# Shortening the tail of the last expert tile, and reordering the post-mixer and pre-FFN normalisation between the Vector and Scalar engines

A Trainium2 kernel in raw Bass, reviewed for correctness before it was run.

## The reference

~~~python
import jax, jax.numpy as jnp
from jax import lax
import numpy as np
D_MODEL = 1024
BATCH = 1
SEQ = 512
DEPTH = 1
CTX_LEN = 256
GRID_W = 64
D_SSD = 1024
SSD_HEAD_DIM = 64
SSD_HEADS = D_SSD // SSD_HEAD_DIM
SSD_GROUPS = 4
SSD_HPG = SSD_HEADS // SSD_GROUPS
SSD_STATE = 128
SSD_CONV = 5
SSD_CHUNK = 128
D_CONV = 1024
SC_WIDTH = 3
D_MIX = D_SSD + D_CONV
XBC_DIM = D_SSD + 2 * SSD_GROUPS * SSD_STATE
IN_COLS = D_SSD + XBC_DIM + 2 * SSD_HEADS + 3 * D_CONV
PEER_HEADS = 8
PEER_N_KEYS = 128
PEER_N_EXPERTS = PEER_N_KEYS * PEER_N_KEYS
PEER_TOPK = 16
PEER_QUERY_DIM = 256
PEER_HALF = PEER_QUERY_DIM // 2
PEER_BLOCK = 128
N_MOD = 6
EPS = 1e-6
kernel_name = "hymba_ssd_shortconv_peer_prefix_block"
def rmsnorm(x, g):
    xf = x.astype(jnp.float32)
    y = xf * lax.rsqrt(jnp.mean(xf * xf, axis=-1, keepdims=True) + EPS)
    return y.astype(x.dtype) * g
def modulate(x, shift, scale):
    return x * (1 + scale) + shift
def dwconv_centred(u, w):
    K = w.shape[0]
    p = K // 2
    L = u.shape[-2]
    up = jnp.pad(u, [(0, 0)] * (u.ndim - 2) + [(p, p), (0, 0)])
    out = up[..., 0:L, :] * w[0]
    for k in range(1, K):
        out = out + up[..., k:k + L, :] * w[k]
    return out
def conv_rows(u, w):
    b, L, C = u.shape
    rows = L // GRID_W
    return dwconv_centred(u.reshape(b, rows, GRID_W, C), w).reshape(b, L, C)
def split_proj(proj):
    o = 0
    z = proj[..., o:o + D_SSD]; o += D_SSD
    xbc = proj[..., o:o + XBC_DIM]; o += XBC_DIM
    dt = proj[..., o:o + 2 * SSD_HEADS]; o += 2 * SSD_HEADS
    g_b = proj[..., o:o + D_CONV]; o += D_CONV
    g_c = proj[..., o:o + D_CONV]; o += D_CONV
    v = proj[..., o:o + D_CONV]
    return z, xbc, dt, g_b, g_c, v
def ssd_chunk_scan(xdt, a, bm, cm, h0):
    b, L, G, R, P = xdt.shape
    N = bm.shape[-1]
    Q = SSD_CHUNK
    nc = L // Q
    xdt = xdt.reshape(b, nc, Q, G, R, P)
    a = a.reshape(b, nc, Q, G, R)
    bm = bm.reshape(b, nc, Q, G, N)
    cm = cm.reshape(b, nc, Q, G, N)
    acs = jnp.cumsum(a, axis=2)
    lower = jnp.tril(jnp.ones((Q, Q), bool))[:, :, None, None]
    seg = acs[:, :, :, None] - acs[:, :, None, :]
    decay = jnp.exp(jnp.where(lower, seg, -jnp.inf))
    cb = jnp.einsum('bclgn,bcsgn->bclsg', cm, bm)
    y_diag = jnp.einsum('bclsg,bclsgr,bcsgrp->bclgrp', cb, decay, xdt)
    to_end = jnp.exp(acs[:, :, -1:] - acs)
    states = jnp.einsum('bclgn,bclgr,bclgrp->bcgrpn', bm, to_end, xdt)
    chunk_decay = jnp.exp(acs[:, :, -1])
    def step(h, inp):
        st, dec = inp
        return h * dec[..., None, None] + st, h
    h_final, h_enter = lax.scan(step, h0, (jnp.moveaxis(states, 1, 0), jnp.moveaxis(chunk_decay, 1, 0)))
    h_enter = jnp.moveaxis(h_enter, 0, 1)
    y_off = jnp.einsum('bclgn,bcgrpn,bclgr->bclgrp', cm, h_enter, jnp.exp(acs))
    return (y_diag + y_off).reshape(b, L, G, R, P), h_final
def ssd_prepare(xbc, dt_raw, conv_fn, conv_w, conv_b, dt_bias, a_log):
    xbc = jax.nn.silu(conv_fn(xbc, conv_w) + conv_b).astype(jnp.float32)
    b, L, _ = xbc.shape
    gn = SSD_GROUPS * SSD_STATE
    xs = xbc[..., :D_SSD].reshape(b, L, SSD_GROUPS, SSD_HPG, SSD_HEAD_DIM)
    bm = xbc[..., D_SSD:D_SSD + gn].reshape(b, L, SSD_GROUPS, SSD_STATE)
    cm = xbc[..., D_SSD + gn:].reshape(b, L, SSD_GROUPS, SSD_STATE)
    dt = jax.nn.softplus(dt_raw.astype(jnp.float32).reshape(b, L, 2, SSD_HEADS) + dt_bias.astype(jnp.float32))
    dt = dt.reshape(b, L, 2, SSD_GROUPS, SSD_HPG)
    a = dt * (-jnp.exp(a_log.astype(jnp.float32))).reshape(2, SSD_GROUPS, SSD_HPG)
    return xs, bm, cm, dt, a
def ssd_direction(xs, bm, cm, dt, a, h0, reverse):
    xdt = xs * dt[..., None]
    if reverse:
        xdt, a, bm, cm = jnp.flip(xdt, 1), jnp.flip(a, 1), jnp.flip(bm, 1), jnp.flip(cm, 1)
    y, h = ssd_chunk_scan(xdt, a, bm, cm, h0)
    if reverse:
        y = jnp.flip(y, 1)
    return y, h
def ssd_bidirectional(xs, bm, cm, dt, a, h0_fwd, h0_bwd):
    y_f, h_f = ssd_direction(xs, bm, cm, dt[:, :, 0], a[:, :, 0], h0_fwd, False)
    y_b, h_b = ssd_direction(xs, bm, cm, dt[:, :, 1], a[:, :, 1], h0_bwd, True)
    return y_f + y_b, h_f, h_b
def ssd_output(y, xs, z, d_skip, norm_g):
    b, L = y.shape[:2]
    y = y + d_skip.astype(jnp.float32).reshape(SSD_GROUPS, SSD_HPG)[..., None] * xs
    y = y.reshape(b, L, D_SSD) * jax.nn.silu(z.astype(jnp.float32))
    yg = y.reshape(b, L, SSD_GROUPS, D_SSD // SSD_GROUPS)
    yg = yg * lax.rsqrt(jnp.mean(yg * yg, axis=-1, keepdims=True) + EPS)
    return yg.reshape(b, L, D_SSD).astype(z.dtype) * norm_g
def shortconv_branch(g_b, g_c, v, conv_fn, w, norm_g):
    return rmsnorm(g_b * conv_fn(g_c * v, w), norm_g)
def token_mixer(h_lat, h_ctx, w_in, ssd_conv_w, ssd_conv_b, dt_bias, a_log, d_skip, ssd_norm_g,
                sc_conv_w, sc_norm_g, w_out, with_ctx_out):
    b = h_lat.shape[0]
    z_l, xbc_l, dt_l, gb_l, gc_l, v_l = split_proj(h_lat @ w_in)
    z_c, xbc_c, dt_c, gb_c, gc_c, v_c = split_proj(h_ctx @ w_in)
    xs_c, bm_c, cm_c, dtd_c, a_c = ssd_prepare(xbc_c, dt_c, dwconv_centred, ssd_conv_w, ssd_conv_b, dt_bias, a_log)
    h0 = jnp.zeros((b, SSD_GROUPS, SSD_HPG, SSD_HEAD_DIM, SSD_STATE), jnp.float32)
    y_c, hc_f, hc_b = ssd_bidirectional(xs_c, bm_c, cm_c, dtd_c, a_c, h0, h0)
    xs_l, bm_l, cm_l, dtd_l, a_l = ssd_prepare(xbc_l, dt_l, conv_rows, ssd_conv_w, ssd_conv_b, dt_bias, a_log)
    y_l, _, _ = ssd_bidirectional(xs_l, bm_l, cm_l, dtd_l, a_l, hc_f, hc_b)
    out_l = jnp.concatenate([ssd_output(y_l, xs_l, z_l, d_skip, ssd_norm_g),
                             shortconv_branch(gb_l, gc_l, v_l, conv_rows, sc_conv_w, sc_norm_g)], axis=-1) @ w_out
    out_c = None
    if with_ctx_out:
        out_c = jnp.concatenate([ssd_output(y_c, xs_c, z_c, d_skip, ssd_norm_g),
                                 shortconv_branch(gb_c, gc_c, v_c, dwconv_centred, sc_conv_w, sc_norm_g)], axis=-1) @ w_out
    return out_l, out_c
def peer(h, w_q, keys, u_tab, v_tab):
    b, L, D = h.shape
    tok = h.reshape(-1, PEER_BLOCK, D)
    def block(xb):
        T = xb.shape[0]
        q = (xb @ w_q).reshape(T, PEER_HEADS, 2, PEER_HALF)
        s = jnp.einsum('thpd,hpnd->thpn', q, keys).astype(jnp.float32)
        sv, si = lax.top_k(s, PEER_TOPK)
        cand = (sv[:, :, 0, :, None] + sv[:, :, 1, None, :]).reshape(T, PEER_HEADS, PEER_TOPK * PEER_TOPK)
        cv, ci = lax.top_k(cand, PEER_TOPK)
        i1 = jnp.take_along_axis(si[:, :, 0], ci // PEER_TOPK, axis=-1)
        i2 = jnp.take_along_axis(si[:, :, 1], ci % PEER_TOPK, axis=-1)
        eid = i1 * PEER_N_KEYS + i2
        g = jax.nn.softmax(cv, axis=-1).astype(xb.dtype)
        u = jnp.take(u_tab, eid, axis=0)
        act = jax.nn.gelu(jnp.einsum('thkd,td->thk', u, xb))
        return jnp.einsum('thk,thkd->td', g * act, jnp.take(v_tab, eid, axis=0))
    return lax.map(block, tok).reshape(b, L, D)
def setup_inputs(seed: int = 0) -> dict:
    key = jax.random.key(seed)
    ks = jax.random.split(key, 24)
    nrm = lambda k, shape, s: jax.random.normal(k, shape, jnp.float32) * s
    gain = lambda k, n: 1.0 + nrm(k, (DEPTH, n), 0.05)
    u = jax.random.uniform(ks[10], (DEPTH, 2, SSD_HEADS), jnp.float32)
    dt0 = jnp.exp(u * (np.log(0.1) - np.log(0.001)) + np.log(0.001)).astype(jnp.float32)
    dt_bias = dt0 + jnp.log(-jnp.expm1(-dt0))
    a_log = jnp.log(jax.random.uniform(ks[11], (DEPTH, 2, SSD_HEADS), jnp.float32, 1.0, 16.0))
    return {
        'x': nrm(ks[0], (BATCH, SEQ, D_MODEL), 1.0),
        'c': nrm(ks[1], (BATCH, D_MODEL), 1.0),
        'ctx': nrm(ks[2], (BATCH, CTX_LEN, D_MODEL), 1.0),
        'c_ctx': nrm(ks[3], (D_MODEL,), 1.0),
        'w_ada': nrm(ks[4], (DEPTH, D_MODEL, N_MOD * D_MODEL), 0.5 * D_MODEL ** -0.5),
        'b_ada': nrm(ks[5], (DEPTH, N_MOD * D_MODEL), 0.02),
        'g_pre_mix': gain(ks[6], D_MODEL),
        'g_post_mix': gain(ks[7], D_MODEL),
        'g_pre_ffn': gain(ks[8], D_MODEL),
        'g_post_ffn': gain(ks[9], D_MODEL),
        'w_in': nrm(ks[12], (DEPTH, D_MODEL, IN_COLS), D_MODEL ** -0.5),
        'ssd_conv_w': nrm(ks[13], (DEPTH, SSD_CONV, XBC_DIM), SSD_CONV ** -0.5),
        'ssd_conv_b': nrm(ks[14], (DEPTH, XBC_DIM), 0.02),
        'ssd_dt_bias': dt_bias,
        'ssd_a_log': a_log,
        'ssd_d': 1.0 + nrm(ks[15], (DEPTH, SSD_HEADS), 0.1),
        'ssd_norm_g': gain(ks[16], D_SSD),
        'sc_conv_w': nrm(ks[17], (DEPTH, SC_WIDTH, D_CONV), SC_WIDTH ** -0.5),
        'sc_norm_g': gain(ks[18], D_CONV),
        'w_out': nrm(ks[19], (DEPTH, D_MIX, D_MODEL), D_MIX ** -0.5),
        'peer_w_q': nrm(ks[20], (DEPTH, D_MODEL, PEER_HEADS * PEER_QUERY_DIM), D_MODEL ** -0.5),
        'peer_keys': nrm(ks[21], (DEPTH, PEER_HEADS, 2, PEER_N_KEYS, PEER_HALF), PEER_HALF ** -0.5),
        'peer_u': nrm(ks[22], (DEPTH, PEER_N_EXPERTS, D_MODEL), D_MODEL ** -0.5),
        'peer_v': nrm(ks[23], (DEPTH, PEER_N_EXPERTS, D_MODEL), D_MODEL ** -0.5),
    }
def reference(x, c, ctx, c_ctx, w_ada, b_ada, g_pre_mix, g_post_mix, g_pre_ffn, g_post_ffn,
              w_in, ssd_conv_w, ssd_conv_b, ssd_dt_bias, ssd_a_log, ssd_d, ssd_norm_g,
              sc_conv_w, sc_norm_g, w_out, peer_w_q, peer_keys, peer_u, peer_v):
    x_lat, x_ctx = x, ctx
    for layer in range(DEPTH):
        last = layer == DEPTH - 1
        mod_l = (jax.nn.silu(c) @ w_ada[layer] + b_ada[layer])[:, None, :]
        mod_c = jax.nn.silu(c_ctx) @ w_ada[layer] + b_ada[layer]
        sh1_l, sc1_l, gt1_l, sh2_l, sc2_l, gt2_l = jnp.split(mod_l, N_MOD, axis=-1)
        sh1_c, sc1_c, gt1_c, sh2_c, sc2_c, gt2_c = jnp.split(mod_c, N_MOD, axis=-1)
        h_l = modulate(rmsnorm(x_lat, g_pre_mix[layer]), sh1_l, sc1_l)
        h_c = modulate(rmsnorm(x_ctx, g_pre_mix[layer]), sh1_c, sc1_c)
        mix_l, mix_c = token_mixer(h_l, h_c, w_in[layer], ssd_conv_w[layer], ssd_conv_b[layer],
                                   ssd_dt_bias[layer], ssd_a_log[layer], ssd_d[layer], ssd_norm_g[layer],
                                   sc_conv_w[layer], sc_norm_g[layer], w_out[layer], not last)
        x_lat = x_lat + gt1_l * rmsnorm(mix_l, g_post_mix[layer])
        h2_l = modulate(rmsnorm(x_lat, g_pre_ffn[layer]), sh2_l, sc2_l)
        x_lat = x_lat + gt2_l * rmsnorm(peer(h2_l, peer_w_q[layer], peer_keys[layer], peer_u[layer], peer_v[layer]),
                                        g_post_ffn[layer])
        if not last:
            x_ctx = x_ctx + gt1_c * rmsnorm(mix_c, g_post_mix[layer])
            h2_c = modulate(rmsnorm(x_ctx, g_pre_ffn[layer]), sh2_c, sc2_c)
            x_ctx = x_ctx + gt2_c * rmsnorm(peer(h2_c, peer_w_q[layer], peer_keys[layer], peer_u[layer], peer_v[layer]),
                                            g_post_ffn[layer])
    return x_lat
_drawn_inputs = setup_inputs
def setup_inputs(seed=0):
    import zlib
    import numpy as np
    out = dict(_drawn_inputs(seed))
    spreads = {}
    factors = {'g_post_ffn': 3.797}
    for name, (base, spread) in spreads.items():
        noise = np.random.default_rng([zlib.crc32(name.encode()), seed]).standard_normal(out[name].shape)
        drawn = base * np.exp(spread * noise) if base else spread * noise
        out[name] = __import__('jax').numpy.asarray(drawn.astype(out[name].dtype))
    for name, factor in factors.items():
        out[name] = (out[name] * factor).astype(out[name].dtype)
    return out
~~~

## The kernel before

This version passed the check below.

Parts that the change does not touch are left out, as marked.

~~~python
from collections import deque
from contextlib import ExitStack
import concourse.bass as bass
from concourse import mybir
F32 = mybir.dt.float32
U32 = mybir.dt.uint32
ALU = mybir.AluOpType
ACT = mybir.ActivationFunctionType
AX = mybir.AxisListType.X
P = 128
EPS = 1e-6
KB = 256
CONV_K, SC_K = 5, 3
TOP = 16
NBANK = 8
GRID = 64
TINY = -3.0e38
def build(nc, x, ctx_in, rows_a, rows_b, w_ada, w_in, w_dt, conv_w, dt_bias, a_log, d_skip, w_out, w_q, keys,
          uv_tab, out):
    SEQ, D = x.shape[1], x.shape[2]
    CTX = ctx_in.shape[1]
    KD = D // P
    LT, CT = SEQ // P, CTX // P
    NT = LT + CT
    HEADS = dt_bias.shape[2]
    XBC = conv_w.shape[2]
    NXB = XBC // P
    NX = D // P
    NG = (NXB - NX) // 2
    HPG = HEADS // NG
    HD = D // HEADS
    GW = HPG * HD
    NCTX = NX + NG
    NQ, NKEYS = keys.shape[1], keys.shape[2]
    PH = NQ // 2
    NE = PH * TOP
    WCOL = 256
    T_XBC = D // WCOL
    T_GB = T_XBC + XBC // WCOL
    T_GC, T_V = T_GB + D // WCOL, T_GB + 2 * D // WCOL
    WRING = 4
    NA = LT // 2
    HS = NA * P
    halves = (range(NA), range(NA, LT))
    SETUP = ["rowsA", ("ada1", 0), "rowsB", ("hT", 0), ("hT", 1), ("ada1", 1), ("ada1T", 0), ("hT", 2), ("hT", 3),
# ... lines 46 to 63 left out
    NXST = 3
    SCHED = [("x", k) for k in range(NXST)]
# ... lines 66 to 117 left out
    NPK = LT * NE
    NBT = NPK // 2
    BT = NE // 2
    BP = TOP
    QB = NQ // 4
    units = [(2 * tp + i, 2 * qh + k) for tp in range(2) for qh in range(QB // 2) for i in range(2) for k in range(2)]
    assert len(set(units)) == LT * QB
    NUA = len(units) // 2
# ... lines 126 to 161 left out
    for n, (kind, ct) in enumerate(projs):
        product(8 + n, ("proj", n))
        p = late_pair(8 + n)
        if kind == "v":
            dve_side[p + 1].append(("conv", ct))
        elif kind == "gb":
            dve_side[p + 1].append(("gate", ct))
            act_side[p + 2].append(("sq", ct))
# ... lines 170 to 175 left out
    for i in range(16):
        product(s + i, ("wo", i // 4, i // 2 % 2, i % 2))
        if i == 1:
            p = late_pair(s + i)
# ... lines 180 to 183 left out
        if i % 4 == 3:
            dve_side[late_pair(s + i) + 2].append(("mix", i // 4))
    p = late_pair(s + 15) + 3
    act_side[p].append(("n1", NA))
    act_side[p].append(("n1", NA + 1))
    act_side[90].append(("rows",))
    both_pairs = set()
    for i, (kind, m) in enumerate((kind, m) for kind in ("n2", "n4") for m in halves[1]):
        for n in range(2):
            at_pair = p + 1 + 2 * i + n + (kind == "n4")
            dve_side[at_pair].append((kind, m, n))
            both_pairs.add(at_pair)
    act_side[p + 2].append(("n3", NA))
    act_side[p + 4].append(("n3", NA + 1))
    p += 10
    for i, m in enumerate(halves[1]):
        pe_side[p + i].append(("h2T", m))
        act_side[p + i + 1].append(("h2T", m))
    p += 2
    for n, u in enumerate(units[NUA:]):
        query_unit(u, p + 6 * n)
    def by_pe(n):
        return n % 2 == 1 or n // 2 in both_pairs
    pe_rows, dve_rows = [0], [0]
    for n in range(NPK):
        pe_rows.append(pe_rows[-1] + by_pe(n))
        dve_rows.append(dve_rows[-1] + (not by_pe(n)))
    SLOTS = 6
    S_ROWS, S_QT, S_SCUR, S_H2, S_X1, S_W0, S_W1 = range(SLOTS, SLOTS + 7)
    slot_comes = {24: S_ROWS, 68: S_QT, 100: S_SCUR, 216: S_ROWS, 276: S_H2, 282: S_X1, 302: S_W0, 308: S_W1}
    slot_goes = {170: S_ROWS, 200: S_QT}
    slot_of, slot_uses, prior_row, slots_at, last_before = [], [], [], [], {}
    order, last_row, uses = deque(range(SLOTS)), {}, {}
    for n in range(NPK):
        if n in slot_comes:
            order.appendleft(slot_comes[n])
        if n in slot_goes:
            order.remove(slot_goes[n])
# ... lines 222 to 233 left out
    def rows_in_turn(first, side):
        seq = list(first)
        for j in range(NBT):
            if j and j % BT == 0:
                seq.append(("vs", j // BT - 1))
            seq.append(("pk", j))
            seq += side[j]
            if j in rank_done:
                seq.append(("rank", rank_done[j]))
            if j in norm_due:
                seq.append(("norm", norm_due[j]))
            if j >= BT and j % BT in (0, 1, 3, 4):
                seq.append(("fin", j // BT - 1, (0, 1, 3, 4).index(j % BT)))
        return seq + [("vs", LT - 1)] + [("fin", LT - 1, n) for n in range(4)]
    RANK_PIECES = 40
# ... lines 249 to 256 left out
    PE_SEQ = rows_in_turn(first_unit + [("wa", 1, 0, 0, i) for i in range(2)] + [("wa", 1, 1, part, i) for part in (1, 0) for i in range(2)],
                          pe_side)
    ACT_SEQ = rows_in_turn(first_unit + [("rank", 0), ("wad", 1, 1), ("rank", 1)], act_side)
    DVE_SEQ = rows_in_turn([("rank", 0), ("norm", 0), ("wad", 1, 0), ("rank", 1), ("norm", 1)], dve_side)
# ... lines 261 to 288 left out
    with ExitStack() as stack:
        def sb(name, shape, dt=F32):
            return stack.enter_context(nc.sbuf_tensor(name, shape, dt))
        def sem(name):
            return stack.enter_context(nc.semaphore(name))
# ... lines 294 to 342 left out
        row_scratch = nc.dram_tensor("row_scratch", (4 * KD, P), F32).ap()
# ... lines 344 to 349 left out
        NGS = len(gslot)
# ... lines 351 to 353 left out
        NDG = 4
# ... lines 355 to 358 left out
        A_CW, A_CB, A_NG, A_SG, A_C = 0, 80, 96, 104, 112
        B_SW, B_GPM, B_GQM, B_GPF, B_GQF, B_BA = 0, 24, 32, 40, 48, 56
# ... lines 361 to 367 left out
        SM = [P, 2, NT, HEADS]
        NSM = 2 * NT * HEADS
# ... lines 370 to 395 left out
        bank = [stack.enter_context(nc.psum_tensor(f"bank{i}", [P, 512], F32)) for i in range(NBANK)]
# ... lines 397 to 466 left out
        def row_done(eng, n):
            if by_pe(n):
                eng.wait_ge(s_peused, pe_rows[n + 1])
            else:
                eng.wait_ge(s_vadd, dve_rows[n + 1])
        def row_u(n):
            return gslot[slot_of[n]][:, 0:D]
        def row_v(n):
            return gslot[slot_of[n]][:, D:2 * D]
        loads, users = [], []
# ... lines 477 to 487 left out
        def mixer_loads(half):
# ... lines 489 to 496 left out
            if half == 0:
                for part in (1, 0):
                    for i in range(2):
                        add_load(w_out, part * (D // WCOL) + i, ("wa", 1, 0, part))
                return
            for n in range(D // WCOL):
                for part in range(2):
                    add_load(w_out, part * (D // WCOL) + n, ("wo", n, part, half))
        def query_loads(half):
            wq_0[half] = len(loads)
            for n in range(2 * QB):
                last = [u for u in units if u[1] == n // 2 and u[0] in halves[half]][-1]
                add_load(w_q, n, ("q", *last))
        mixer_loads(0)
# ... lines 511 to 515 left out
        def _(sp):
            sp.dma_start(rowA, rows_a).then_inc(s_rows, 16)
            for n, (w, j) in enumerate(loads):
                if n == wq_0[0]:
                    await_filled(sp, ("ob", LT - 1, 1))
                    for part in (1, 0):
                        for i in range(2):
                            slot = 2 * (1 - part) + i
                            sp.dma_start(wod[slot].rearrange("p k n -> p (k n)"),
                                         w_out[part * (D // WCOL) + 2 + i]).then_inc(s_wod[slot], 16)
                if n == wq_0[1]:
                    await_filled(sp, ("ss", 1))
                    sp.dma_start(x1[1], x[0, HS:SEQ].rearrange("(m p) d -> p m d", p=P)).then_inc(s_x1B, 16)
                for m in {2: (0, 1), 3: (2, 3), 4: (4, 5)}.get(n, ()):
                    src = x[0, m * P:(m + 1) * P] if m < LT else ctx_in[0, (m - LT) * P:(m - LT + 1) * P]
                    sp.dma_start(xin[:, m], src).then_inc(s_x[m], 16)
                if n >= WRING:
                    user = users[n - WRING]
                    if isinstance(user, int):
                        sp.wait_ge(s_wused, user)
                    else:
                        await_filled(sp, user)
                sp.dma_start(wring[:, n % WRING].rearrange("p k n -> p (k n)"), w[j]).then_inc(s_w[n % WRING], 16)
            for t in range(LT):
                sp.wait_ge(s_fin, t + 1)
                sp.dma_start(out[0, t * P:(t + 1) * P, :], x1t[t]).then_inc(s_out[t // NA], 16)
            for n in range(2):
                sp.wait_ge(s_out[n], 16 * NA)
        @block.gpsimd
        def _(pool):
            nc.gpsimd.memset(ident[:], 0.0).then_inc(s_cst2, 1)
            nc.gpsimd.memset(upper[:], 1.0).then_inc(s_cst2, 1)
            nc.gpsimd.memset(lower[:], 1.0).then_inc(s_cst2, 1)
            nc.gpsimd.memset(ones[:], 1.0).then_inc(s_cst2, 1)
            nc.gpsimd.iota(iota_i[:], pattern=[[1, TOP]], base=0, channel_multiplier=0).then_inc(s_cst2, 1)
            pool.wait_ge(s_cst2, 5)
            nc.gpsimd.affine_select(out=ident[:], in_=ident[:], compare_op=ALU.not_equal, fill=1.0, base=0,
                                    pattern=[[-1, P]], channel_multiplier=1).then_inc(s_const, 1)
            nc.gpsimd.affine_select(out=upper[:], in_=upper[:], compare_op=ALU.is_ge, fill=0.0, base=0,
                                    pattern=[[1, P]], channel_multiplier=-1).then_inc(s_const, 1)
            nc.gpsimd.affine_select(out=lower[:], in_=lower[:], compare_op=ALU.is_ge, fill=0.0, base=0,
                                    pattern=[[-1, P]], channel_multiplier=1).then_inc(s_const, 1)
            nc.gpsimd.tensor_copy(iota_j[:], iota_i[:]).then_inc(s_const, 1)
# ... lines 559 to 564 left out
            for n in range(N_ADA2):
                g, i = n // 2, n % 2
                acc = asum[:, g % 2, i * WCOL:(i + 1) * WCOL]
                if i == 0 and g >= 2:
                    await_filled(pool, ("ada2", g - 2))
                pool.wait_ge(s_wada[i], 16 * (g + 1))
# ... lines 571 to 597 left out
            for kind, n in SCHED:
                if kind == "r":
# ... lines 600 to 619 left out
                    n_r += 1
                    if waiting and n_r >= waiting[0][1] + 3:
                        squares(waiting.pop(0)[0])
                elif kind == "proj" and projs[n][0] == "gb":
# ... lines 624 to 626 left out
            await_filled(pool, ("gb", NX - 1, 0))
            pool.dma_start(x1[0], x[0, 0:HS].rearrange("(m p) d -> p m d", p=P)).then_inc(s_x1, 16)
            await_filled(pool, ("ob", LT - 1, 1))
            pool.dma_start(kTt[:].rearrange("p a b -> p (a b)"), keys.rearrange("d a n -> d (a n)")).then_inc(s_keys, 16)
            for n in range(NPK):
# ... lines 632 to 637 left out
                elif n in (3, 5):
                    await_filled(pool, ("wa", 1, 1, 1 if n == 3 else 0))
                slot = slot_of[n]
                if n in slot_comes:
                    if slot == S_ROWS:
                        pool.wait_ge(s_h2, NA if n // NE < 1 else LT)
                    elif slot == S_QT:
                        await_filled(pool, ("s", *units[NUA - 1]))
                    elif slot == S_SCUR:
                        pool.wait_ge(s_cv, QB + 1)
                    elif slot == S_H2:
                        pool.wait_ge(s_fin, NA)
                    elif slot == S_X1:
                        pool.wait_ge(s_out[0], 16 * NA)
                    else:
                        await_filled(pool, ("q", LT - 1, 2))
# ... lines 654 to 659 left out
        def _(pe):
# ... lines 661 to 774 left out
            NSC = NT * HEADS
# ... lines 776 to 910 left out
            def queries_T(m):
                pe.wait_ge(s_h2, m + 1)
                for h in range(2):
                    ps = claim(("h2T", m, h))
# ... lines 915 to 954 left out
            def first_query_T(i):
                ps = claim(("qT0", i))
                await_read(pe, ("q0", i))
                for a in range(2):
                    last = tr(ps[:, a * P:(a + 1) * P], qt[:, 0, (2 * i + a) * P:(2 * i + a + 1) * P], ident[:])
                filled(last, ("qT0", i))
            def first_scores(i):
                ps = claim(("s0", i))
                pe.wait_ge(s_keys, 16)
                await_read(pe, ("qT0", i))
                for a in range(2):
                    last = mm(ps[:, a * P:(a + 1) * P], qTt[:, 0, 2 * i + a, :], kTt[:, 2 * i + a, :],
                              start=True, stop=True)
                filled(last, ("s0", i))
            def add_row(n):
                t, last_one = n // NE, n % NE == NE - 1
                k = pe_rows[n]
                first = k == pe_rows[t * NE]
                acc = [claim(("vs", t, h)) if first else bank_of(("vs", t, h)) for h in range(2)]
                pe.wait_ge(s_diag, k + 1)
                landed(pe, n)
                for h in range(2):
                    last = mm(acc[h][:, :], diag[:, k % NDG], row_v(n)[:, h * 512:(h + 1) * 512],
                              start=first, stop=last_one)
                    if last_one and h == 0:
                        filled(last, ("vs", t, 0))
                if not last_one:
                    last.then_inc(s_peused, 1)
                else:
                    filled(last, ("vs", t, 1))
                    await_filled(pe, ("vs", t, 1))
                    nc.tensor.sem_inc(s_peused, 1)
            def add_rows(j):
                for n in (2 * j, 2 * j + 1):
                    if by_pe(n):
                        add_row(n)
            parts = {"h2T": queries_T, "q": query_half, "qT": query_T, "s": scores, "pk": add_rows,
                     "q0": first_query, "qT0": first_query_T, "s0": first_scores, "wa": wo_early,
                     "z": lambda hq, i: z_part(hq, 1, i), "proj": lambda n: proj(n, 1), "yT": y_transpose,
                     "ss": lambda: sum_squares(1), "wo": lambda nq, part, i: wo_part(nq, part, i, 1)}
            for kind, *n in PE_SEQ:
                if kind in parts:
                    parts[kind](*n)
        @block.scalar
        def _(act):
            A = nc.scalar.activation
# ... lines 1001 to 1011 left out
            for pair in range(NT // 2):
                ms = (2 * pair, 2 * pair + 1)
                for m in ms:
                    act.wait_ge(s_x[m], 16)
                    A(junk[:, m], xin[:, m], ACT.Square, accum_out=ssum[:, m:m + 1]).then_inc(s_ss, 1)
                act.wait_ge(s_ss, 2 * pair + 2)
                A(rstd[:, ms[0]:ms[1] + 1], ssum[:, ms[0]:ms[1] + 1], ACT.Sqrt, bias=epsc[:, 0:1],
# ... lines 1019 to 1069 left out
            def group_squares(m):
# ... lines 1071 to 1076 left out
                for g in range(NG):
                    k = m * NG + g
                    A(dst[:, g * GW:(g + 1) * GW], src[:, g * GW:(g + 1) * GW], ACT.Square,
                      accum_out=gss[:, k:k + 1]).then_inc(s_gss, 1)
            def group_root(half):
                act.wait_ge(s_gss, (half + 1) * NA * NG)
                cols = slice(half * NA * NG, (half + 1) * NA * NG)
                A(grs[:, cols], gss[:, cols], ACT.Sqrt, bias=epsc[:, 0:1], scale=1.0 / GW).then_inc(s_groot, 1)
            def sc_root(half):
                await_read(act, ("ss", half))
# ... lines 1087 to 1102 left out
            for kind, n in SCHED:
# ... lines 1104 to 1110 left out
                elif kind == "r":
# ... lines 1112 to 1121 left out
                    if n == (LT - 1, NG - 1):
                        act.wait_ge(s_rowst, 16)
                        act.dma_start(all_rows, row_scratch.rearrange("(a r) p -> a (r p)", a=1)
                                      .partition_broadcast(P)[:, 0]).then_inc(s_rowb, 16)
            for ct in range(NX - 2, NX):
                sc_scale(ct)
            sc_root(0)
            def sc_drain(nq, half):
                ps = await_bank(act, ("wo", nq, 1, half))
                if nq >= 2:
                    await_read(act, ("wo", nq - 2, 0, half))
                for i, m in enumerate(halves[half]):
                    last = A(sBt[:, nq % 2, i * WCOL:(i + 1) * WCOL], ps[:, i * WCOL:(i + 1) * WCOL], ACT.Copy,
                             scale=scss[:, m:m + 1])
                release(last, ("wo", nq, 1, half))
            def sc_early(m, np):
                ps = await_bank(act, ("wa", m, np, 1))
                if m:
                    await_read(act, ("wa", m - 1, np, 0))
                release(A(sBt[:, np], ps[:, :], ACT.Copy, scale=scss[:, m:m + 1]), ("wa", m, np, 1))
            def tiles(m):
                return (m, m + 1) if m < NA else (NA, LT)
            def mix_root(m):
                a, b = tiles(m)
                act.wait_ge(s_mss, b)
                A(mrs[:, a:b], mss[:, a:b], ACT.Sqrt, bias=epsc[:, 0:1], scale=1.0 / D).then_inc(s_mr, 1)
            def x1_squares(m):
                act.wait_ge(s_x1n, m + 1)
                A(mix[m], x1t[m], ACT.Square, accum_out=xss[:, m:m + 1]).then_inc(s_xss, 1)
            def x1_root(m):
                a, b = tiles(m)
                act.wait_ge(s_xss, b)
                A(xrs[:, a:b], xss[:, a:b], ACT.Sqrt, bias=epsc[:, 0:1], scale=1.0 / D).then_inc(s_xr, 1)
            def mix_squares(m):
                if m < NA:
                    for np in range(2):
                        await_read(act, ("wa", m, np, 0))
                else:
                    await_read(act, ("wo", 3, 0, 1))
                A(h2[m], mix[m], ACT.Square, accum_out=mss[:, m:m + 1]).then_inc(s_mss, 1)
                if m != NA:
                    mix_root(m)
            def x1_norm(m):
                x1_squares(m)
                if m != NA:
                    x1_root(m)
            act.wait_ge(s_scn, 1)
            for np in range(2):
                sc_early(0, np)
            mix_squares(0)
            y_drain(1)
            x1_norm(0)
            sc_early(1, 0)
            def late_modulation():
                row_done(act, last_before[S_ROWS])
                act.dma_start(late_rows, row_scratch[2 * KD:4 * KD].rearrange("(a r) p -> a (r p)", a=1)
                              .partition_broadcast(P)[:, 0]).then_inc(s_rowb, 16)
            def queries_T(m):
                for h in range(2):
# ... lines 1181 to 1221 left out
            def pick(j):
                t, k = j // BT, 2 * j % NE
                act.wait_ge(s_dot, 2 * j + 2)
                A(gelu[:, k:k + 2], dots[:, k:k + 2], ACT.Gelu_apprx_tanh).then_inc(s_gelu, 1)
                act.wait_ge(s_gelu, j + 1)
                h = 2 * j // TOP
                act.wait_ge(s_gready, h + 1 if h < 2 else h // 2 + 2)
                for i in range(2):
                    A(wexp[:, k + i:k + i + 1], gate[t % 2][:, k + i:k + i + 1], ACT.Copy,
                      scale=gelu[:, k + i:k + i + 1]).then_inc(s_wexp, 1)
                act.wait_ge(s_wexp, 2 * j + 2)
                for i in range(2):
                    if by_pe(2 * j + i):
                        r = pe_rows[2 * j + i]
                        if r >= NDG:
                            act.wait_ge(s_peused, r - NDG + 1)
                        A(diag[:, r % NDG], ident[:], ACT.Copy, scale=wexp[:, k + i:k + i + 1]).then_inc(s_diag, 1)
            def products(t):
                if t:
                    act.wait_ge(s_fin, t)
                for h in range(2):
                    ps = await_bank(act, ("vs", t, h))
                    release(A(vbuf[:, h * 512:(h + 1) * 512], ps[:, :], ACT.Copy), ("vs", t, h))
                await_read(act, ("vs", t, 1))
                nc.scalar.sem_inc(s_vcp, 1)
            def finish(t, n):
                if n == 2:
                    act.wait_ge(s_fss, t + 1)
                    A(frs[:], fss[:], ACT.Sqrt, bias=epsc[:, 0:1], scale=1.0 / D).then_inc(s_froot, 1)
            def late_z(hq, i):
                if i:
                    ps = await_bank(act, ("z", hq, 1))
                    if hq >= 2:
                        act.wait_ge(s_zy, hq - 1)
                    release(A(sBt[:, hq % 2], ps[:, :], ACT.Silu), ("z", hq, 1))
            def late_proj(n):
                if projs[n][0] == "gc":
                    gate_copy(projs[n][1], 1)
            def late_squares(ct):
                await_read(act, ("gb", ct, 1))
                if ct:
                    act.wait_ge(s_sqaB, ct)
                A(sq[1], scT[1][:, ct], ACT.Square).then_inc(s_sqB, 1)
                A(scT[1][:, ct], scT[1][:, ct], ACT.Copy, scale=colA[:, A_SG + ct:A_SG + ct + 1]).then_inc(s_scB, 1)
            def late_wo(nq, part, i):
                if part and i:
                    if nq == 0:
                        act.wait_ge(s_scn, 2)
                    sc_drain(nq, 1)
            parts = {"rows": late_modulation, "h2T": queries_T, "q": query_half, "qT": query_T, "s": scores, "rank": gates,
                     "pk": pick, "vs": products, "fin": finish, "z": late_z, "gs": group_squares,
                     "gr": lambda: group_root(1), "proj": late_proj, "sq": late_squares, "yT": y_drain,
                     "sr": lambda: sc_root(1), "wo": late_wo, "n1": mix_squares, "n3": x1_norm,
                     "q0": first_query, "qT0": first_query_T, "s0": first_scores, "wad": sc_early}
            for kind, *n in ACT_SEQ:
# ... lines 1277 to 1279 left out
        def _(dve):
            V = nc.vector
            count = [0]
            def post(ins):
                count[0] += 1
                ins.then_inc(s_dve, 1)
# ... lines 1286 to 1288 left out
            def link(ins):
                post(ins)
                settle()
            def read_link(ins, name):
                release(ins, name)
                await_read(dve, name)
# ... lines 1295 to 1311 left out
            for pair in range(NT // 2):
                cols = slice(2 * pair, 2 * pair + 2)
                dve.wait_ge(s_sqrt, pair + 1)
                V.reciprocal(rstd[:, cols], rstd[:, cols]).then_inc(s_rstd, 1)
                if pair:
                    mod_piece(pair - 1)
# ... lines 1318 to 1399 left out
            NSC = NT * HEADS
# ... lines 1401 to 1509 left out
            def group_scale(m):
                if m % NA == 0:
                    dve.wait_ge(s_groot, m // NA + 1)
                    cols = slice(m * NG, (m + NA) * NG)
                    link(V.reciprocal(grs[:, cols], grs[:, cols]))
                y = (zs[:, m] if m < NA else yB[:, m - NA]).rearrange("p (g w) -> p g w", g=NG)
                V.tensor_tensor(y, y, grs[:, m * NG:(m + 1) * NG].unsqueeze(2).to_broadcast([P, NG, GW]),
                                ALU.mult).then_inc(s_yn, 1)
            def sc_inverse(half):
                dve.wait_ge(s_scr, half + 1)
                link(V.reciprocal(scss[:, half * NA:(half + 1) * NA], scss[:, half * NA:(half + 1) * NA]))
                V.sem_inc(s_scn, 1)
            def y_drain(m):
                ps = await_bank(dve, ("yT", m, 1))
                for k in range(4):
                    kk = 4 + k
                    last = V.tensor_scalar(yT_tile(m, kk), ps[:, k * P:(k + 1) * P],
                                           colA[:, A_NG + kk:A_NG + kk + 1], None, ALU.mult)
                release(last, ("yT", m, 1))
            await_read(dve, ("z", 3, 0))
# ... lines 1530 to 1532 left out
            for kind, n in SCHED:
                if kind in parts:
                    parts[kind](n)
            def wo_drain(nq, half):
                ps = await_bank(dve, ("wo", nq, 0, half))
                await_read(dve, ("wo", nq, 1, half))
                release(V.tensor_tensor(mixes[half][:, :, nq * WCOL:(nq + 1) * WCOL],
                                        ps[:, :].rearrange("p (m n) -> p m n", m=NA),
                                        sBt[:, nq % 2].rearrange("p (m n) -> p m n", m=NA), ALU.add),
                        ("wo", nq, 0, half))
            def mix_early(m, np):
                ps = await_bank(dve, ("wa", m, np, 0))
                await_read(dve, ("wa", m, np, 1))
                release(V.tensor_tensor(mix[m][:, np * 512:(np + 1) * 512], ps[:, :], sBt[:, np], ALU.add),
                        ("wa", m, np, 0))
            def add_mix(m, n=None):
                if m <= NA and n != 1:
                    dve.wait_ge(s_mr, m + 1)
                    if m < NA:
                        for np in range(2):
                            await_read(dve, ("wa", m, np, 0))
                        dve.wait_ge(s_rowb, 16)
                        dve.wait_ge(s_x1, 16)
                        cols = slice(m, m + 1)
                    else:
                        await_read(dve, ("wo", 3, 0, 1))
                        dve.wait_ge(s_x1B, 16)
                        cols = slice(NA, LT)
                    link(V.reciprocal(mrs[:, cols], mrs[:, cols]))
                if n != 1:
                    post(V.scalar_tensor_tensor(out=mix[m], in0=mix[m], scalar=mrs[:, m:m + 1],
                                                in1=rows[ROW_GT1], op0=ALU.mult, op1=ALU.mult))
                if n != 0:
                    settle()
                    V.tensor_tensor(x1t[m], x1t[m], mix[m], ALU.add).then_inc(s_x1n, 1)
            def modulated(m, n=None):
                if m <= NA and n != 1:
                    dve.wait_ge(s_xr, m + 1)
                    if m == NA:
                        dve.wait_ge(s_rowb, 32)
                    cols = slice(m, m + 1) if m < NA else slice(NA, LT)
                    link(V.reciprocal(xrs[:, cols], xrs[:, cols]))
                if n != 1:
                    post(V.scalar_tensor_tensor(out=h2[m], in0=x1t[m], scalar=xrs[:, m:m + 1],
                                                in1=rows[ROW_SC2], op0=ALU.mult, op1=ALU.mult))
                if n != 0:
                    settle()
                    V.tensor_tensor(h2[m], h2[m], rows[ROW_SH2], ALU.add).then_inc(s_h2, 1)
            sc_sum(0)
            sc_inverse(0)
            for np in range(2):
                mix_early(0, np)
            add_mix(0)
            y_drain(1)
            modulated(0)
            def after(step):
                dve.wait_ge(s_dve, step)
            def top16(vals, out_v, out_i):
                n = range(len(vals))
                step = {}
                for i in n:
                    step[i] = post(V.max(out_v[i][:, 0:8], vals[i]))
                    yield
                for i in n:
                    after(step[i])
                    step[i] = post(V.max_index(out_i[i][:, 0:8], out_v[i][:, 0:8], vals[i]))
                    yield
                for i in n:
                    after(step[i])
                    step[i] = post(V.match_replace(vals[i], out_v[i][:, 0:8], vals[i], TINY))
                    yield
                for i in n:
                    after(step[i])
                    step[i] = post(V.max(out_v[i][:, 8:16], vals[i]))
                    yield
                for i in n:
                    after(step[i])
                    step[i] = post(V.max_index(out_i[i][:, 8:16], out_v[i][:, 8:16], vals[i]))
                    yield
                after(step[n[-1]])
            sq2 = [P, TOP, TOP]
            def rank(g):
# ... lines 1615 to 1643 left out
                after(step)
                step = post(V.tensor_tensor(oh, oh, si[:, 0:nl].unsqueeze(2).to_broadcast(shape), ALU.mult))
                yield
                after(step)
                step = post(V.tensor_reduce(e12[:, 0:nl], oh, AX, ALU.add))
                yield
                after(step)
                e = e12[:].rearrange("p (h s) k -> p h s k", s=2)
                step = post(V.scalar_tensor_tensor(out=e[:, 0:nh, 0], in0=e[:, 0:nh, 0], scalar=float(NKEYS),
                                                   in1=e[:, 0:nh, 1], op0=ALU.mult, op1=ALU.add))
                yield
# ... lines 1655 to 1659 left out
            def gate_norm(g):
# ... lines 1661 to 1664 left out
                link(V.tensor_reduce(gsum[:, 0:nh], gaten[:, 0:nh], AX, ALU.add))
                link(V.reciprocal(ginv[:, 0:nh], gsum[:, 0:nh]))
                V.tensor_tensor(gate[t % 2][:, lo:lo + nh * TOP].rearrange("p (h k) -> p h k", k=TOP), gaten[:, 0:nh],
                                ginv[:, 0:nh].unsqueeze(2).to_broadcast([P, nh, TOP]), ALU.mult).then_inc(s_gready, 1)
            ranking = None
            def pick(j):
                nonlocal ranking
                t = j // BT
                for n in (2 * j, 2 * j + 1):
                    landed(dve, n)
                    k = n % NE
                    V.tensor_tensor_reduce(row_u(n), row_u(n), h2[t], 1.0, 0.0, ALU.mult, ALU.add,
                                           dots[:, k:k + 1]).then_inc(s_dot, 1)
                g, pieces = rank_at[j]
                if pieces:
                    if g != (rank_at[j - 1][0] if j else None):
                        ranking = rank(g)
                    for _ in range(pieces):
                        next(ranking, None)
                n = 2 * j
                if by_pe(n):
                    return
                w = wexp[:, n % NE:n % NE + 1]
                dve.wait_ge(s_wexp, n + 1)
                if dve_rows[n] == dve_rows[t * NE]:
                    V.tensor_scalar(vacc, row_v(n), w, None, ALU.mult).then_inc(s_vadd, 1)
                else:
                    dve.wait_ge(s_vadd, dve_rows[n])
                    V.scalar_tensor_tensor(out=vacc, in0=row_v(n), scalar=w, in1=vacc,
                                           op0=ALU.mult, op1=ALU.add).then_inc(s_vadd, 1)
            def rank_end(g):
                for _ in rank(g) if g < 2 else ranking:
                    pass
            def products(t):
                dve.wait_ge(s_vcp, t + 1)
                dve.wait_ge(s_vadd, dve_rows[(t + 1) * NE])
                link(V.tensor_tensor(vbuf, vbuf, vacc, ALU.add))
            def finish(t, n):
                if n == 1:
                    V.tensor_tensor_reduce(h2[t], vbuf, vbuf, 1.0, 0.0, ALU.mult, ALU.add,
                                           fss[:]).then_inc(s_fss, 1)
                elif n == 3:
                    dve.wait_ge(s_froot, t + 1)
                    link(V.reciprocal(frs[:], frs[:]))
                    link(V.scalar_tensor_tensor(out=h2[t], in0=vbuf, scalar=frs[:, 0:1],
                                                in1=rows[ROW_GT2], op0=ALU.mult, op1=ALU.mult))
                    V.tensor_tensor(x1t[t], x1t[t], h2[t], ALU.add).then_inc(s_fin, 1)
            def late_z(hq):
                await_read(dve, ("z", hq, 1))
                cols = slice(hq * WCOL, (hq + 1) * WCOL)
                post(V.tensor_tensor(yB[:, :, cols], yB[:, :, cols],
                                     sBt[:, hq % 2].rearrange("p (m n) -> p m n", m=NA), ALU.mult))
                settle()
                V.sem_inc(s_zy, 1)
            def late_squares(ct):
# ... lines 1720 to 1722 left out
                else:
                    dve.wait_ge(s_sqaB, ct)
                    V.tensor_tensor(sqacc[1], sqacc[1], sq[1], ALU.add).then_inc(s_sqaB, 1)
            parts = {"rank": rank_end, "norm": gate_norm, "pk": pick, "vs": products, "fin": finish,
                     "zy": late_z, "gn": group_scale, "conv": lambda ct: conv(ct, 1),
                     "gate": lambda ct: gated(ct, 1), "sqa": late_squares, "yT": y_drain, "ss": lambda: sc_sum(1),
                     "sx": lambda: sc_inverse(1), "mix": lambda nq: wo_drain(nq, 1), "n2": add_mix, "n4": modulated,
                     "wad": mix_early}
            for kind, *n in DVE_SEQ:
                if kind in parts:
                    parts[kind](*n)
_INS = ["x", "ctx", "rows_a", "rows_b", "w_ada", "w_in", "w_dt", "ssd_conv_w", "ssd_dt_bias", "ssd_a_log", "ssd_d",
# ... lines 1735 to 1753 left out
def kernel(**inputs):
# ... lines 1755 to 1760 left out
    for name in _INS:
        a = np.ascontiguousarray(inputs[name])
        arrays[f"in_{name}"] = a
        args.append(nc.dram_tensor(f"in_{name}", a.shape, mybir.dt.from_np(a.dtype), kind="ExternalInput").ap())
    out = nc.dram_tensor("out", inputs["x"].shape, F32, kind="ExternalOutput").ap()
# ... lines 1766 to 1769 left out
~~~

## The change

The final tile should finish sooner. Its last gathered row moves from the PE to the Vector engine, so the PSUM sum can be folded into `vacc` early, the square sum runs on the Scalar engine beside the gain multiply, and the output leaves in two column halves. The two normalisations are also rearranged: the gain multiply is done while the Scalar engine computes the root, and the reciprocal root enters in one fused multiply-add. To free `h2[m]` for that product, the discarded output of the Scalar engine's squares goes to `vbuf` or `vacc`.

~~~diff
--- before.py
+++ after.py
@@ -202,9 +202,9 @@
     p += 2
     for n, u in enumerate(units[NUA:]):
         query_unit(u, p + 6 * n)
     def by_pe(n):
-        return n % 2 == 1 or n // 2 in both_pairs
+        return n < NPK - 1 and (n % 2 == 1 or n // 2 in both_pairs)
     pe_rows, dve_rows = [0], [0]
     for n in range(NPK):
         pe_rows.append(pe_rows[-1] + by_pe(n))
         dve_rows.append(dve_rows[-1] + (not by_pe(n)))
@@ -535,13 +535,17 @@
                         sp.wait_ge(s_wused, user)
                     else:
                         await_filled(sp, user)
                 sp.dma_start(wring[:, n % WRING].rearrange("p k n -> p (k n)"), w[j]).then_inc(s_w[n % WRING], 16)
-            for t in range(LT):
+            for t in range(LT - 1):
                 sp.wait_ge(s_fin, t + 1)
                 sp.dma_start(out[0, t * P:(t + 1) * P, :], x1t[t]).then_inc(s_out[t // NA], 16)
+            for h in range(2):
+                cols = slice(h * 512, (h + 1) * 512)
+                sp.wait_ge(s_fin, LT + h)
+                sp.dma_start(out[0, (LT - 1) * P:LT * P, cols], x1t[LT - 1][:, cols]).then_inc(s_out[1], 16)
             for n in range(2):
-                sp.wait_ge(s_out[n], 16 * NA)
+                sp.wait_ge(s_out[n], 16 * (NA + n))
         @block.gpsimd
         def _(pool):
             nc.gpsimd.memset(ident[:], 0.0).then_inc(s_cst2, 1)
             nc.gpsimd.memset(upper[:], 1.0).then_inc(s_cst2, 1)
@@ -966,10 +970,10 @@
                     last = mm(ps[:, a * P:(a + 1) * P], qTt[:, 0, 2 * i + a, :], kTt[:, 2 * i + a, :],
                               start=True, stop=True)
                 filled(last, ("s0", i))
             def add_row(n):
-                t, last_one = n // NE, n % NE == NE - 1
-                k = pe_rows[n]
+                t, k = n // NE, pe_rows[n]
+                last_one = k + 1 == pe_rows[(t + 1) * NE]
                 first = k == pe_rows[t * NE]
                 acc = [claim(("vs", t, h)) if first else bank_of(("vs", t, h)) for h in range(2)]
                 pe.wait_ge(s_diag, k + 1)
                 landed(pe, n)
@@ -1157,9 +1161,9 @@
                     for np in range(2):
                         await_read(act, ("wa", m, np, 0))
                 else:
                     await_read(act, ("wo", 3, 0, 1))
-                A(h2[m], mix[m], ACT.Square, accum_out=mss[:, m:m + 1]).then_inc(s_mss, 1)
+                A(vbuf if m else vacc, mix[m], ACT.Square, accum_out=mss[:, m:m + 1]).then_inc(s_mss, 1)
                 if m != NA:
                     mix_root(m)
             def x1_norm(m):
                 x1_squares(m)
@@ -1238,14 +1242,19 @@
                         A(diag[:, r % NDG], ident[:], ACT.Copy, scale=wexp[:, k + i:k + i + 1]).then_inc(s_diag, 1)
             def products(t):
                 if t:
                     act.wait_ge(s_fin, t)
+                if t == LT - 1:
+                    return
                 for h in range(2):
                     ps = await_bank(act, ("vs", t, h))
                     release(A(vbuf[:, h * 512:(h + 1) * 512], ps[:, :], ACT.Copy), ("vs", t, h))
                 await_read(act, ("vs", t, 1))
                 nc.scalar.sem_inc(s_vcp, 1)
             def finish(t, n):
+                if t == LT - 1 and n == 1:
+                    act.wait_ge(s_vadd, dve_rows[NPK])
+                    A(vbuf, vacc, ACT.Square, accum_out=fss[:]).then_inc(s_fss, 1)
                 if n == 2:
                     act.wait_ge(s_fss, t + 1)
                     A(frs[:], fss[:], ACT.Sqrt, bias=epsc[:, 0:1], scale=1.0 / D).then_inc(s_froot, 1)
             def late_z(hq, i):
@@ -1544,41 +1553,46 @@
                 ps = await_bank(dve, ("wa", m, np, 0))
                 await_read(dve, ("wa", m, np, 1))
                 release(V.tensor_tensor(mix[m][:, np * 512:(np + 1) * 512], ps[:, :], sBt[:, np], ALU.add),
                         ("wa", m, np, 0))
+            def mixed(m):
+                if m < NA:
+                    for np in range(2):
+                        await_read(dve, ("wa", m, np, 0))
+                    dve.wait_ge(s_rowb, 16)
+                else:
+                    await_read(dve, ("wo", 3, 0, 1))
             def add_mix(m, n=None):
-                if m <= NA and n != 1:
-                    dve.wait_ge(s_mr, m + 1)
-                    if m < NA:
-                        for np in range(2):
-                            await_read(dve, ("wa", m, np, 0))
-                        dve.wait_ge(s_rowb, 16)
-                        dve.wait_ge(s_x1, 16)
-                        cols = slice(m, m + 1)
-                    else:
-                        await_read(dve, ("wo", 3, 0, 1))
-                        dve.wait_ge(s_x1B, 16)
-                        cols = slice(NA, LT)
-                    link(V.reciprocal(mrs[:, cols], mrs[:, cols]))
                 if n != 1:
-                    post(V.scalar_tensor_tensor(out=mix[m], in0=mix[m], scalar=mrs[:, m:m + 1],
-                                                in1=rows[ROW_GT1], op0=ALU.mult, op1=ALU.mult))
+                    mixed(m)
+                    post(V.tensor_tensor(h2[m], mix[m], rows[ROW_GT1], ALU.mult))
                 if n != 0:
+                    if m <= NA:
+                        dve.wait_ge(s_mr, m + 1)
+                        if m < NA:
+                            dve.wait_ge(s_x1, 16)
+                            cols = slice(m, m + 1)
+                        else:
+                            dve.wait_ge(s_x1B, 16)
+                            cols = slice(NA, LT)
+                        post(V.reciprocal(mrs[:, cols], mrs[:, cols]))
                     settle()
-                    V.tensor_tensor(x1t[m], x1t[m], mix[m], ALU.add).then_inc(s_x1n, 1)
+                    V.scalar_tensor_tensor(out=x1t[m], in0=h2[m], scalar=mrs[:, m:m + 1], in1=x1t[m],
+                                           op0=ALU.mult, op1=ALU.add).then_inc(s_x1n, 1)
             def modulated(m, n=None):
-                if m <= NA and n != 1:
-                    dve.wait_ge(s_xr, m + 1)
+                if n != 1:
+                    dve.wait_ge(s_x1n, m + 1)
                     if m == NA:
                         dve.wait_ge(s_rowb, 32)
-                    cols = slice(m, m + 1) if m < NA else slice(NA, LT)
-                    link(V.reciprocal(xrs[:, cols], xrs[:, cols]))
-                if n != 1:
-                    post(V.scalar_tensor_tensor(out=h2[m], in0=x1t[m], scalar=xrs[:, m:m + 1],
-                                                in1=rows[ROW_SC2], op0=ALU.mult, op1=ALU.mult))
+                    post(V.tensor_tensor(h2[m], x1t[m], rows[ROW_SC2], ALU.mult))
                 if n != 0:
+                    if m <= NA:
+                        dve.wait_ge(s_xr, m + 1)
+                        cols = slice(m, m + 1) if m < NA else slice(NA, LT)
+                        post(V.reciprocal(xrs[:, cols], xrs[:, cols]))
                     settle()
-                    V.tensor_tensor(h2[m], h2[m], rows[ROW_SH2], ALU.add).then_inc(s_h2, 1)
+                    V.scalar_tensor_tensor(out=h2[m], in0=h2[m], scalar=xrs[:, m:m + 1], in1=rows[ROW_SH2],
+                                           op0=ALU.mult, op1=ALU.add).then_inc(s_h2, 1)
             sc_sum(0)
             sc_inverse(0)
             for np in range(2):
                 mix_early(0, np)
@@ -1680,27 +1694,47 @@
                     if g != (rank_at[j - 1][0] if j else None):
                         ranking = rank(g)
                     for _ in range(pieces):
                         next(ranking, None)
-                n = 2 * j
-                if by_pe(n):
-                    return
-                w = wexp[:, n % NE:n % NE + 1]
-                dve.wait_ge(s_wexp, n + 1)
-                if dve_rows[n] == dve_rows[t * NE]:
-                    V.tensor_scalar(vacc, row_v(n), w, None, ALU.mult).then_inc(s_vadd, 1)
-                else:
-                    dve.wait_ge(s_vadd, dve_rows[n])
-                    V.scalar_tensor_tensor(out=vacc, in0=row_v(n), scalar=w, in1=vacc,
-                                           op0=ALU.mult, op1=ALU.add).then_inc(s_vadd, 1)
+                if j == NBT - 1:
+                    dve.wait_ge(s_vadd, dve_rows[2 * j])
+                    for h in range(2):
+                        ps = await_bank(dve, ("vs", LT - 1, h))
+                        read_link(V.tensor_tensor(vacc[:, h * 512:(h + 1) * 512], vacc[:, h * 512:(h + 1) * 512],
+                                                  ps[:, :], ALU.add), ("vs", LT - 1, h))
+                for n in (2 * j, 2 * j + 1):
+                    if by_pe(n):
+                        continue
+                    w = wexp[:, n % NE:n % NE + 1]
+                    dve.wait_ge(s_wexp, n + 1)
+                    if dve_rows[n] == dve_rows[t * NE]:
+                        V.tensor_scalar(vacc, row_v(n), w, None, ALU.mult).then_inc(s_vadd, 1)
+                    else:
+                        dve.wait_ge(s_vadd, dve_rows[n])
+                        V.scalar_tensor_tensor(out=vacc, in0=row_v(n), scalar=w, in1=vacc,
+                                               op0=ALU.mult, op1=ALU.add).then_inc(s_vadd, 1)
             def rank_end(g):
                 for _ in rank(g) if g < 2 else ranking:
                     pass
             def products(t):
+                if t == LT - 1:
+                    dve.wait_ge(s_vadd, dve_rows[NPK])
+                    return
                 dve.wait_ge(s_vcp, t + 1)
                 dve.wait_ge(s_vadd, dve_rows[(t + 1) * NE])
                 link(V.tensor_tensor(vbuf, vbuf, vacc, ALU.add))
             def finish(t, n):
+                if t == LT - 1:
+                    if n == 1:
+                        link(V.tensor_tensor(h2[t], vacc, rows[ROW_GT2], ALU.mult))
+                    elif n == 3:
+                        dve.wait_ge(s_froot, t + 1)
+                        link(V.reciprocal(frs[:], frs[:]))
+                        for h in range(2):
+                            cols = slice(h * 512, (h + 1) * 512)
+                            V.scalar_tensor_tensor(out=x1t[t][:, cols], in0=h2[t][:, cols], scalar=frs[:, 0:1],
+                                                   in1=x1t[t][:, cols], op0=ALU.mult, op1=ALU.add).then_inc(s_fin, 1)
+                    return
                 if n == 1:
                     V.tensor_tensor_reduce(h2[t], vbuf, vbuf, 1.0, 0.0, ALU.mult, ALU.add,
                                            fss[:]).then_inc(s_fss, 1)
                 elif n == 3:
~~~

## The check

The check is the build for the chip, then a run in the instruction-level simulator with its race detector on. The run must end, and the outputs must be finite and agree with the reference within bounds. The ways it can end:

A. it passes
B. a data race: two accesses to the same memory (SBUF, PSUM or DRAM) that nothing orders, a PSUM bank conflict among them
C. a semaphore race: a wait that different increments can meet, or an increment or clear that is not ordered with a wait and can change what the wait sees
D. deadlock or hang: instructions wait on each other for ever, whether the build finds the cycle, the simulator stops, or the run times out
E. NaN or inf turns up in an output or on the way
F. wrong values: finite, but they differ from the reference by more than the check allows
G. a read of memory that was never written or still holds another tile's data, or an access out of bounds
H. the build refuses the kernel: no space, an operand or instruction that the hardware rules do not allow, or a check of the builder such as low-precision accumulation
I. the chip stops the program with an error

## The review, before the run

The sizes are LT=4, NA=2, NE=128, NPK=512, NBT=256.

**Row split.** `by_pe` now excludes row 511, so pair 255 belongs wholly to DVE. For tiles 0–2 the last PE row is still the odd row NE-1. For tile 3 it is row 509, and `last_one = k + 1 == pe_rows[(t + 1) * NE]` finds it, so `stop` and both `filled` calls still happen. PE row 509 needs only ACT `pick(254)`, hence only dots up to 510. DVE's `await_bank` in `pick(255)` comes after its own dots 511 and 512, so there is no cycle.

**vacc at the end.** The fold waits on `s_vadd >= dve_rows[2 * j]`. `read_link` settles each half. Rows 510 and 511 then wait on `dve_rows[510]` and `dve_rows[511]`. ACT's square and DVE's gain multiply both wait on `dve_rows[NPK]`, and both only read `vacc`. Only one input of the fold is in PSUM.

**Semaphore totals.**
- `s_vcp` stops at 3, and its only waits are for 1 to 3.
- `s_fss` gets three DVE increments and a fourth from ACT. ACT has passed `wait_ge(s_fin, 3)` by then, because that wait stands before the early return, so the third and fourth are ordered.
- `s_fin` ends at 5, and SP waits for 4 and 5.
- `s_out[1]` gets 48 and the wait is `16 * (NA + n)` = 48. `s_out[0]` stays at 32, which the pool's S_X1 wait needs.
- The second half of `x1t[3]` is written while the first half is being sent; the columns are disjoint, as are the DRAM bytes.

**h2[m] as product buffer.** `mixed(m)` keeps the old data waits: both `("wa", m, np, 0)` reads, or `("wo", 3, 0, 1)`. DVE therefore writes `h2[m]` no earlier, relative to PE and the drains, than ACT's discarded write did. The product is settled before the `x1t` update reads it. `modulated` overwrites `h2[m]` only after `wait_ge(s_x1n, m + 1)`, which covers that read and the read of the new `x1t`. ACT's later square into `mix[m]` waits on `s_x1n`, after DVE's read of `mix[m]` was settled.

**Roots.** `s_mr` and `s_xr` reach 1, 2, 3, and the waits are m+1 for m up to 2. The reciprocals for tiles 2 and 3 are settled in tile 2's second part, before tile 3 uses its column. Algebraically, (mix·g)·r + x1 and (x1·s)·r + shift are the old formulas.

**vbuf and vacc as discard space.** Tile 0 writes `vacc` before any row accumulates; DVE's first `vacc` write later waits on `s_wexp`. Tile 1 uses `vbuf` well before `products(0)` at pair 64.

Tiles 2 and 3 run near pair 90, as the `("rows",)` step and the slot changes at rows 200 and 216 suggest. That is after `finish(0, 3)` read `vbuf` at pair 68 under `link`, and ACT has since waited on later `s_dot` increments. It is also before `products(1)` at 128.

If `vbuf` and `vacc` are views of older mixer buffers, that layout is in the omitted lines. By tile 1 both `wa` outputs have been read.

**Least trusted place.** `("n1", NA)` and `("n1", NA + 1)` run back to back on ACT, and both write `vbuf` with no wait on `s_mss` between them. This is a same-engine write after write of data nobody reads. ACT retires in order, as shown by `sc_drain` releasing only on its last activation. The passing kernel already overwrites `scT[1][:, ct]` directly after the square that reads it, with no wait. A detector that treats write-after-write more strictly than that would object here. The Trainium skill's VectorE page records the same-engine danger as a read after a write, and no such read exists here.

**Safe elsewhere.** Shapes and dtypes are unchanged in kind. `fss` and `frs` reuse is covered by `s_fin >= 3`. `rows[ROW_SC2]` for tile 2 still waits on `s_rowb >= 32`. The diagonal ring still follows `s_peused`.

Chances: A 0.77, B 0.12, C 0.02, D 0.03, E 0.01, F 0.02, G 0.01, H 0.02, I 0.00.

Forecast: A

## The result

The version failed with a data race.

~~~text
RaceCondition: Single-core race (core 0)
WRITE(arena) without proper synchronization with prior op WRITE(arena) which is Activation instruction #630, but this WRITE is only synchronized with Activation instructions through #628.
Prior Instruction I-7582 : ACT Activation wait:S[bank2_free]>=41 out=[dt.float32@arena_set+40960:[[50176, 128], [1, 1024]], dt.float32@mss_set+2:[[4, 128], [1, 1]]] in=[dt.float32@arena_set+34816:[[50176, 128], [1, 1024]], 0, 1, 0] func=ActivationFunctionType.Square  update:S[mix_squares]++1
Current Instruction I-7584 : ACT Activation wait:S[bank2_free]>=41 out=[dt.float32@arena_set+40960:[[50176, 128], [1, 1024]], dt.float32@mss_set+3:[[4, 128], [1, 1]]] in=[dt.float32@arena_set+35840:[[50176, 128], [1, 1024]], 0, 1, 0] func=ActivationFunctionType.Square  update:S[mix_squares]++1
~~~

## The repair

A later version passed the same check. Against the failing version:

~~~diff
--- before.py
+++ after.py
@@ -1156,18 +1156,20 @@
                 a, b = tiles(m)
                 act.wait_ge(s_xss, b)
                 A(xrs[:, a:b], xss[:, a:b], ACT.Sqrt, bias=epsc[:, 0:1], scale=1.0 / D).then_inc(s_xr, 1)
             def mix_squares(m):
                 if m < NA:
                     for np in range(2):
                         await_read(act, ("wa", m, np, 0))
                 else:
                     await_read(act, ("wo", 3, 0, 1))
+                if m > 1:
+                    act.wait_ge(s_mss, m)
                 A(vbuf if m else vacc, mix[m], ACT.Square, accum_out=mss[:, m:m + 1]).then_inc(s_mss, 1)
                 if m != NA:
                     mix_root(m)
             def x1_norm(m):
                 x1_squares(m)
                 if m != NA:
                     x1_root(m)
             act.wait_ge(s_scn, 1)
             for np in range(2):
~~~

## Why

**The fault.** The change redirected the discarded output of the Scalar engine's squares. Before, each tile used its own buffer:

`A(h2[m], mix[m], ACT.Square, accum_out=mss[:, m:m + 1]).then_inc(s_mss, 1)`

After, three of the four tiles share one:

`A(vbuf if m else vacc, mix[m], ACT.Square, ...)`

Tile 0 writes `vacc`; tiles 1, 2 and 3 all write `vbuf`. Whether successive writes are ordered depends on what follows each square:

- After tile 1, `m != NA` holds, so `mix_root(1)` runs. `tiles(1)` gives (1, 2), so it waits for `s_mss` to reach 2. The Scalar engine has then observed the completion of tile 1's square.
- After tile 2, `m` equals `NA`, so `mix_root` is skipped. One root serves tiles 2 and 3 together, after tile 3's square.
- Tile 3's square therefore comes next. The schedule makes two consecutive appends, `("n1", NA)` and `("n1", NA + 1)`, to the same list `act_side[p]`, so no other item of the list stands between them.

The only wait in front of tile 3's square is `await_read(act, ("wo", 3, 0, 1))`. Tile 2 has already met the same condition, and it says nothing about tile 2's own write.

**The message.** Both instructions write `arena_set+40960`, 1024 elements wide: this is `vbuf`. Their accumulators are `mss_set+2` and `mss_set+3`, which name tiles 2 and 3. Their inputs lie 1024 elements apart, at 34816 and 35840, as `mix[2]` and `mix[3]` would. Both carry the same wait, `S[bank2_free]>=41`, and both increment `mix_squares`, the semaphore behind `s_mss`. The checker says that the second is synchronized with Scalar-engine instructions only through #628, while the first is #630. The second write has thus observed no completion of the first, and the two cover the same bytes.

In the version before the change the outputs were `h2[2]` and `h2[3]`, so the missing wait did not matter.

**The repair.** It adds two lines before the square:

`if m > 1:`
`act.wait_ge(s_mss, m)`

Each square increments `s_mss` once. For m=3 the wait is for 3, which is reached only when tile 2's square has completed. That orders the two writes. It cannot hang, because the increment belongs to an earlier instruction of the same engine.

For m=2 the wait is for 2, which `mix_root(1)` already waited for, so on that pair of writes it adds nothing. The printed repair has no other change, and that version passed.

The repair establishes a real order between the writes. It changes no value that the printed code reads: both outputs are discarded, and the sums go to separate `mss` columns. Before the repair, `mix_root(3)` already waited for `s_mss` to reach 4, so anything the Scalar engine did after it came after both squares.

**What stays open.** A separate discard buffer for tile 3 should also remove the overlap; that is not run. The message does not identify #628 by code line.

## On a chip

In the code shown the overlap should do no harm on a chip: no instruction reads the two discarded outputs, the accumulators are distinct, and `mix_root(3)` waits for `s_mss` to reach 4 before the engine goes on. This rests on the code; the Trainium skill's VectorE page reports stale data for same-engine reads after writes without a semaphore, but measures nothing for two writes by the Scalar engine.

## The review in hindsight

The review found the exact place. It called `("n1", NA)` and `("n1", NA + 1)` the least trusted, noted that both "write `vbuf` with no wait on `s_mss` between them", gave B 0.12 and still chose A.

The step that went wrong was accepting two precedents that do not match. "ACT retires in order, as shown by `sc_drain` releasing only on its last activation": the two activations in `sc_drain` write disjoint column ranges of `sBt`, so they show nothing about rewriting the same bytes. In-order completion also serves whoever waits on the last one; the next instruction has not waited for the first write. The `scT[1][:, ct]` case is a write after a read, not a write after a write.

The code held evidence the other way. `junk[:, m]` gives each discarded square its own slice, the old `h2[m]` did the same, and the pool engine waits for `s_cst2` to reach 5 between its own memsets and the selects that rewrite three of those tiles (a weaker hint, since the selects also read them). That nobody reads the data says whether values suffer, not whether the check objects.

## What to carry to other kernels

When a change sends several discarded outputs to one scratch buffer, check each consecutive pair of writers for a wait on the first one's completion, even on the same engine. Look for the iteration in which the usual intervening wait is skipped, as `if m != NA` skips `mix_root` here. A precedent for an unguarded pair counts only if it is the same kind of hazard on the same bytes: disjoint slices and a write after a read do not vouch for a write after a write.
